# A change to a kernel

A Trainium2 kernel in Tile. Each change is traced through the code before it is run; then its result is given, and at the end why.

## The inputs

From the reference program:

~~~python
D_MODEL = 1024
BATCH = 1
SEQ = 512
DEPTH = 1
HEAD_DIM = 64
W_BR = D_MODEL // 2
N_BRANCH = 3
H_A = W_BR // HEAD_DIM
MOBA_BLOCK = 256
MOBA_TOPK = 3
MOBA_QCHUNK = 32
DIL_PAIRS = ((128, 1), (512, 4), (2048, 16))
N_DIL = len(DIL_PAIRS)
H_B = W_BR // HEAD_DIM
DIL_QCHUNK = 64
H_C = W_BR // HEAD_DIM
KV_C = 2
SWA_WINDOW = 128
N_BUCKETS = 32
REL_MAX_DIST = 2048
H_TOT = H_A + N_DIL * H_B + H_C
OFF_A = 0
OFF_B = H_A
OFF_C = H_A + N_DIL * H_B
EPS = 1e-6
NEG_INF = -1e30
SPLIT_SIZES = ([W_BR] * 4
               + [N_DIL * W_BR] * 3 + [W_BR]
               + [W_BR, KV_C * HEAD_DIM, KV_C * HEAD_DIM, W_BR]
               + [N_BRANCH * D_MODEL])
C_IN = int(sum(SPLIT_SIZES))
SPLIT_POINTS = [int(v) for v in np.cumsum(SPLIT_SIZES)[:-1]]
kernel_name = "hybrid_moba_dilated_swa_gated_trunk"
_drawn_inputs = setup_inputs
def setup_inputs(seed: int = 0) -> dict:
    key = jax.random.key(seed)
    ks = jax.random.split(key, 8)
    x = jax.random.normal(ks[0], (BATCH, SEQ, D_MODEL), jnp.float32)
    ln_g = 1.0 + 0.02 * jax.random.normal(ks[1], (DEPTH, D_MODEL), jnp.float32)
    w_in = jax.random.normal(ks[2], (DEPTH, D_MODEL, C_IN), jnp.float32) * D_MODEL ** -0.5
    qk_g = 1.0 + 0.02 * jax.random.normal(ks[3], (DEPTH, 6, HEAD_DIM), jnp.float32)
    sinks = 0.5 * jax.random.normal(ks[4], (DEPTH, H_C), jnp.float32)
    w_branch = jax.random.normal(ks[5], (DEPTH, N_BRANCH, W_BR, D_MODEL), jnp.float32) * W_BR ** -0.5
    w_out = jax.random.normal(ks[6], (DEPTH, D_MODEL, D_MODEL), jnp.float32) * D_MODEL ** -0.5
    rel_bias = 0.2 * jax.random.normal(ks[7], (H_TOT, N_BUCKETS), jnp.float32)
    return {"x": x, "ln_g": ln_g, "w_in": w_in, "qk_g": qk_g, "sinks": sinks,
            "w_branch": w_branch, "w_out": w_out, "rel_bias": rel_bias}
def setup_inputs(seed=0):
    import zlib
    import numpy as np
    out = dict(_drawn_inputs(seed))
    spreads = {}
    factors = {'ln_g': 8.0, 'qk_g': 8.0, 'sinks': 200.0, 'rel_bias': 3.859}
    for name, (base, spread) in spreads.items():
        noise = np.random.default_rng([zlib.crc32(name.encode()), seed]).standard_normal(out[name].shape)
        drawn = base * np.exp(spread * noise) if base else spread * noise
        out[name] = __import__('jax').numpy.asarray(drawn.astype(out[name].dtype))
    for name, factor in factors.items():
        out[name] = (out[name] * factor).astype(out[name].dtype)
    return out
~~~

## The kernel

This version passes the check below.

~~~python
import math
from contextlib import ExitStack
import numpy as np
import concourse.bass as bass
import concourse.tile as tile
from concourse import mybir
F32 = mybir.dt.float32
F32R = mybir.dt.float32r
AF = mybir.ActivationFunctionType
ALU = mybir.AluOpType
AX = mybir.AxisListType
PSUM = bass.MemoryType.PSUM
DRAM = bass.MemoryType.DRAM
S = 512
D = 1024
NT = 4
KT = 8
BIG = 1e30
EPS = 1e-6
WBUFS = 6
LBUFS = 4
KEEP = 2
UNITS = ("A0", "W0", "R0", "Z0", "A1", "W1", "R1", "Z1", "C0", "C1")
SPILL = [(k, h) for k in "ABC" for h in range(2) if UNITS.index(("Z" if k == "B" else k) + str(h)) < len(UNITS) - KEEP]
ORDER = "BAC"
LOEVERY = 4
RATION = {"A0": (48, 0.5), "W0": (48, 0.5), "W1": (48, 0.5), "C0": (8, 0.6), "C1": (0, 0.9)}
KINDS = ("A", "W", "C", "R", "Z")
SPAN = {
    "A": (640, 511, 1, 511),
    "W": (384, 255, 1, 128),
    "C": (384, 255, 1, 127),
    "R": (256, 127, 4, 508),
    "Z": (256, 127, 4, 508),
}
OFF = {}
_o = 0
for _k in KINDS:
    OFF[_k] = _o
    _o += SPAN[_k][0]
NOFF = _o
HEAD0 = {"A": 0, "W": 8, "R": 16, "Z": 24, "C": 32}
QA, KA, VA, GA = 0, 512, 1024, 1536
QB, KB, VB, GB = 2048, 3584, 5120, 6656
QC, KC, VC, GC = 7168, 7680, 7808, 7936
GL = 8448
def shape_constants():
    n_b, max_d = 32, 2048
    half = n_b // 2
    oh = np.zeros((32, NOFF), np.float32)
    mk = np.zeros((8, NOFF), np.float32)
    for k in KINDS:
        n, d0, step, dmax = SPAN[k]
        dist = (d0 - np.arange(n)) * step
        ok = (dist >= 0) & (dist <= dmax)
        if k == "Z":
            ok &= dist % 16 == 0
        dd = np.maximum(dist, 0)
        ratio = np.log(np.maximum(dd, 1).astype(np.float32) / np.float32(half)) / np.float32(
            math.log(max_d / half)
        )
        large = np.minimum(half + (ratio * np.float32(n_b - half)).astype(np.int32), n_b - 1)
        bucket = np.where(dd < half, dd, large)
        cols = OFF[k] + np.arange(n)
        oh[bucket[ok], cols[ok]] = -1.0
        mk[:, cols[~ok]] = BIG
    ident = np.zeros((128, 256), np.float32)
    ident[np.arange(128), np.arange(128)] = 1.0
    ident[np.arange(128), 255 - np.arange(128)] = 1.0
    em = np.zeros((128, 512), np.float32)
    for g in range(4):
        for h in range(8):
            em[32 * g + h, h * 64 : (h + 1) * 64] = 1.0
    oh = np.concatenate([oh, oh])
    return {"c_ident": ident, "c_onehot": oh, "c_mask": mk, "c_expand": em}
def perm_view(v, perm):
    if perm == "R":
        return v.rearrange("p (i r) -> p r i", r=4)
    return v.rearrange("p (t i) -> p t i", i=128)
def body(tc, x, ln_g, w_in, qk_g, sinks, w_branch, w_out, rel_bias, c_ident, c_onehot, c_mask, c_expand, out):
    nc = tc.nc
    V, A, G, T = nc.vector, nc.scalar, nc.gpsimd, nc.tensor
    x2 = x[0]
    out2 = out[0]
    win = w_in[0].rearrange("(k p) c -> p k c", p=128)
    wbr = w_branch[0].rearrange("i (k p) d -> i p k d", p=128)
    wou = w_out[0].rearrange("(k p) e -> p k e", p=128)
    top = ExitStack()
    with top:
        cp = top.enter_context(tc.tile_pool(name="const", bufs=1))
        wp = top.enter_context(tc.tile_pool(name="wts", bufs=WBUFS))
        dp = top.enter_context(tc.tile_pool(name="dscr", bufs=1, space=DRAM))
        idr = cp.tile([128, 256], F32, name="idr")
        ident, rev = idr[:, 0:128], idr[:, 128:256]
        xhi = cp.tile([128, KT, S], F32R, name="xhi")
        xlo = cp.tile([128, KT, S], F32R, name="xlo")
        emat = cp.tile([128, 512], F32R, name="emat")
        mhalf = cp.tile([128, 8], F32, name="mhalf")
        G.memset(mhalf, -0.5)
        warm = cp.tile([128, 8], F32, name="warm")
        A.activation(warm, mhalf, AF.Square)
        gn = cp.tile([128, 6], F32, name="gn")
        gq = cp.tile([128, 6], F32, name="gq")
        gqk = cp.tile([128, 6], F32, name="gqk")
        nsk = cp.tile([128, 8], F32, name="nsk")
        def split_hi(dst, src, eng=A):
            if eng is A:
                A.copy(dst, src)
            else:
                eng.tensor_copy(dst, src)
        def split_lo(dst, src, hi, eng=V):
            eng.tensor_tensor(dst, src, hi.bitcast(F32), ALU.subtract)
        def rsqrt(pool, src, n, inv, tag):
            v = pool.tile([128, n], F32, name="rv" + tag, tag="rv" + tag)
            V.tensor_scalar(v, src, inv, EPS, ALU.mult, ALU.add)
            r = pool.tile([128, n], F32, name="rr" + tag, tag="rr" + tag)
            G.tensor_tensor(r, v, mhalf[:, :n], ALU.pow)
            return r
        nw = [0]
        def load_w(pieces, kts, early=False):
            ncol = sum(n for n, _ in pieces)
            per = 1024 // ncol
            his, los = [], []
            for k0 in range(0, kts, per):
                w = wp.tile([128, per, ncol], F32, name="w32", tag="w32", bufs=LBUFS)
                o = 0
                for n, src in pieces:
                    nc.sync.dma_start(w[:, :, o : o + n], src(k0, k0 + per))
                    o += n
                hi = wp.tile([128, per, ncol], F32R, name="whi", tag="whi")
                lo = wp.tile([128, per, ncol], F32R, name="wlo", tag="wlo")
                nw[0] += 1
                split_hi(hi, w, V if early and nw[0] % 2 else A)
                split_lo(lo, w, hi, G if nw[0] % LOEVERY == 0 else V)
                his.append(hi)
                los.append(lo)
            return (lambda k: his[k // per][:, k % per]), (lambda k: los[k // per][:, k % per])
        def win_piece(c, n):
            return (n, lambda k0, k1: win[:, k0:k1, c : c + n])
        scr = dp.tile([8, NOFF], F32, name="scr")
        osp = dp.tile([len(SPILL), 128, 2, S], F32, name="osp")
        qkv = top.enter_context(tc.tile_pool(name="qkv", bufs=2))
        ps = top.enter_context(tc.tile_pool(name="ps", bufs=2, space=PSUM))
        def toep(h, kind, width):
            return bass.AP(scr.tensor, scr.offset + h * NOFF + OFF[kind], [[1, 128], [1, width]])
        def start_x():
            lrow = qkv.tile([1, D], F32, name="lrow", tag="vhi")
            nc.sync.dma_start(lrow, ln_g)
            ones = qkv.tile([1, 128], F32, name="ones", tag="sq", bufs=1)
            V.memset(ones, 1.0)
            lng = [ps.tile([128, 512], F32, name="lng", tag="po") for _ in range(2)]
            for g in range(2):
                T.matmul(lng[g], ones, lrow[:, g * 512 : g * 512 + 512], start=True, stop=True)
            xts = []
            def load_x(t):
                xt = qkv.tile([128, D], F32, name="xt", tag=("qhi", "qlo")[t % 2])
                nc.sync.dma_start(xt, x2[t * 128 : (t + 1) * 128, :])
                xts.append(xt)
            load_x(0)
            nc.sync.dma_start(idr, c_ident)
            for t in range(NT):
                if t == 1:
                    load_x(1)
                    w = loads(units[0], True)
                    load_x(2)
                    load_x(3)
                xt = xts[t]
                sq = qkv.tile([128, D], F32, name="xsq", tag="klo")
                ss = qkv.tile([128, 1], F32, name="xss", tag="xss")
                A.activation(sq, xt, AF.Square, accum_out=ss)
                r = rsqrt(qkv, ss, 1, 1.0 / D, "x")
                xn = qkv.tile([128, D], F32, name="xn", tag="khi")
                for g in range(2):
                    gs = slice(g * 512, g * 512 + 512)
                    V.scalar_tensor_tensor(xn[:, gs], xt[:, gs], r, lng[g], ALU.mult, ALU.mult)
                    pt = ps.tile([128, 4, 128], F32, name="pt", tag=("tr", "sc")[g])
                    for k in range(4):
                        T.transpose(pt[:, k], xn[:, (g * 4 + k) * 128 : (g * 4 + k + 1) * 128], ident)
                    dh = xhi[:, g * 4 : g * 4 + 4, t * 128 : (t + 1) * 128]
                    dl = xlo[:, g * 4 : g * 4 + 4, t * 128 : (t + 1) * 128]
                    split_hi(dh, pt)
                    split_lo(dl, pt, dh)
            return w
        def start_bias():
            rb = qkv.tile([64, 32], F32, name="rb", tag="qn", bufs=3)
            V.memset(rb, 0.0)
            nc.sync.dma_start(rb[:40, :], rel_bias)
            rp = ps.tile([32, 64], F32, name="rp", tag="sc")
            T.transpose(rp, rb, ident[:64, :64])
            rt = qkv.tile([64, 64], F32R, name="rt", tag="oraw", bufs=4)
            V.tensor_copy(rt[0:32], rp)
            split_lo(rt[32:64], rp, rt[0:32])
            for kinds in (("A", "W"), ("C", "R", "Z")):
                c0 = OFF[kinds[0]]
                n = sum(SPAN[k][0] for k in kinds)
                o32 = qkv.tile([64, 1024], F32, name="o32", tag="oraw", bufs=4)
                oh = qkv.tile([64, 1024], F32R, name="oh", tag="oraw", bufs=4)
                mk = qkv.tile([8, 1024], F32, name="mk", tag="oraw", bufs=4)
                fb = qkv.tile([8, 1024], F32, name="fb", tag="oraw", bufs=4)
                nc.sync.dma_start(o32[:, :n], c_onehot[:, c0 : c0 + n])
                G.tensor_copy(oh[:, :n], o32[:, :n])
                nc.sync.dma_start(mk[:, :n], c_mask[:, c0 : c0 + n])
                for k in kinds:
                    for c in range(0, SPAN[k][0], 512):
                        m = min(512, SPAN[k][0] - c)
                        o = OFF[k] + c - c0
                        pf = ps.tile([8, 512], F32, name="pf", tag="sc")
                        T.matmul(pf[:, :m], rt[:, HEAD0[k] : HEAD0[k] + 8], oh[:, o : o + m], start=True, stop=True)
                        V.tensor_tensor(fb[:, o : o + m], pf[:, :m], mk[:, o : o + m], ALU.add)
                nc.sync.dma_start(scr[:, c0 : c0 + n], fb[:, :n])
            e32 = qkv.tile([128, 512], F32, name="e32", tag="qn", bufs=3)
            nc.sync.dma_start(e32, c_expand)
            V.tensor_copy(emat, e32)
        def start_small():
            for h in range(2):
                nc.sync.dma_start(gn[h * 64 : (h + 1) * 64, :], qk_g[0].rearrange("g d -> d g"))
            V.tensor_scalar(gq, gn, -0.125, None, ALU.mult)
            V.tensor_tensor(gqk[:, 5:6], gq[:, 4:5], gn[:, 5:6], ALU.mult)
            sk = qkv.tile([128, 8], F32, name="sk", bufs=1)
            nc.sync.dma_start(sk, bass.AP(sinks.tensor, sinks.offset, [[0, 128], [1, 8]]))
            V.tensor_scalar(nsk, sk, -1.0, None, ALU.mult)
        def gate_cols(w, c, psum):
            whi, wlo = w
            for k in range(KT):
                a = whi(k)[:, c : c + 128]
                T.matmul(psum, a, xhi[:, k, :], start=(k == 0), stop=False)
                T.matmul(psum, a, xlo[:, k, :], start=False, stop=False)
                T.matmul(psum, wlo(k)[:, c : c + 128], xhi[:, k, :], start=False, stop=(k == KT - 1))
                yield
        tags_raw = ["klo", "vhi", "vlo", "khi", "qhi", "qlo"]
        raws = {}
        jobs = [("raw", br, c0) for br, c0 in ((b, {"A": GA, "B": GB, "C": GC}[b]) for b in ORDER)]
        for dh in range(2):
            for i in ["ABC".index(b) for b in ORDER]:
                jobs += [("gl", dh, i), ("br", dh, i)]
        jobs.append(("out", 0, 0))
        def job_load(n):
            if n >= len(jobs):
                return None
            ty, u, v = jobs[n]
            if ty == "raw":
                return load_w([win_piece(v, 512)], KT)
            if ty == "gl":
                return load_w([win_piece(GL + v * D + u * 512, 512)], KT)
            if ty == "br":
                return load_w([(512, lambda k0, k1: wbr[v, :, k0:k1, u * 512 : u * 512 + 512])], 4)
            return load_w([(1024, lambda k0, k1: wou[:, k0:k1, :])], KT)
        jw = {}
        def raw_columns():
            jw[0] = job_load(0)
            for n in range(3):
                br = jobs[n][1]
                jw[n + 1] = job_load(n + 1)
                for hf in range(2):
                    raw = qkv.tile([128, 2, S], F32, name="graw", tag=tags_raw[n * 2 + hf])
                    for p in range(2):
                        pj = ps.tile([128, 512], F32, name="pj", tag="pj")
                        yield from gate_cols(jw[n], (hf * 2 + p) * 128, pj)
                        A.copy(raw[:, p], pj)
                    raws[br, hf] = raw
        att = ExitStack()
        with att:
            at = att.enter_context(tc.tile_pool(name="att", bufs=2))
            zer = qkv.tile([128, 128], F32, name="zer", tag="qn", bufs=3)
            V.memset(zer, 0.0)
            revr = at.tile([128, 128], F32R, name="revr", bufs=1)
            identr = at.tile([128, 128], F32R, name="identr", bufs=1)
            ws = at.tile([128, NT, 192], F32R, name="ws", bufs=1)
            for c in range(0, 192, 32):
                G.tensor_copy(ws[:, :, c : c + 32], zer.rearrange("p (t c) -> p t c", t=NT))
            pthi = at.tile([128, 1664], F32R, name="pthi", bufs=1)
            ptlo = at.tile([128, 1664], F32R, name="ptlo", bufs=1)
            V.tensor_copy(pthi[:, 1408:1536], zer)
            V.tensor_copy(ptlo[:, 1408:1536], zer)
            def pair_tile(nm):
                return (
                    qkv.tile([128, 2, S], F32R, name=nm + "hi", tag=nm + "hi"),
                    qkv.tile([128, 2, S], F32R, name=nm + "lo", tag=nm + "lo"),
                )
            def full_tile(nm):
                return (qkv.tile([128, 2, S], F32, name=nm + "f", tag=nm + "hi"),)
            def v_tile():
                return (
                    qkv.tile([128, NT, 256], F32R, name="vhi", tag="vhi"),
                    qkv.tile([128, NT, 256], F32R, name="vlo", tag="vlo"),
                )
            def stack_queries(qn, dst, tsl):
                q3 = qn[:, :256].rearrange("p (h d) -> p h d", d=64)
                qs = qkv.tile([128, 4, 128], F32R, name="qs", tag="qn", bufs=3)
                V.tensor_copy(qs[:, :, 0:64], q3)
                V.tensor_tensor(qs[:, :, 64:128], q3, qs[:, :, 0:64].bitcast(F32), ALU.subtract)
                tr = ps.tile([128, 4, 128], F32R, name="tr", tag="tr")
                for h in range(4):
                    T.transpose(tr[:, h], qs[:, h], revr)
                tf = tr.bitcast(F32)
                for i in range(2):
                    A.copy(dst[i][:, :, tsl], tf[:, 2 * i : 2 * i + 2])
            def project(pieces, perm, w, qbuf=None):
                whi, wlo = w
                ncol = sum(p[2] for p in pieces)
                for t in range(NT):
                    tsl = slice(t * 128, (t + 1) * 128)
                    pj = ps.tile([128, 512], F32, name="pj", tag="pj")
                    for k in range(KT):
                        xh = perm_view(xhi[:, k, :], perm)[:, t]
                        xl = perm_view(xlo[:, k, :], perm)[:, t]
                        T.matmul(pj[:, :ncol], xh, whi(k), start=(k == 0), stop=False)
                        T.matmul(pj[:, :ncol], xh, wlo(k), start=False, stop=False)
                        T.matmul(pj[:, :ncol], xl, whi(k), start=False, stop=(k == KT - 1))
                        if k < KT - 1:
                            yield
                    n = sum(p[2] for p in pieces if p[0] in "qskK")
                    nh = n // 64
                    if n:
                        if qbuf is None:
                            qn = qkv.tile([128, 512], F32, name="qn", tag="qn", bufs=3)
                        else:
                            qn = qbuf[:, t]
                        A.copy(qn[:, :n], pj[:, :n])
                        sq = qkv.tile([128, 512], F32, name="sq", tag="sq", bufs=1)
                        A.activation(sq[:, :n], qn[:, :n], AF.Square)
                        ss = qkv.tile([128, 8], F32, name="ss", tag="ss")
                        V.tensor_reduce(
                            ss[:, :nh], sq[:, :n].rearrange("p (h d) -> p h d", d=64), AX.X, ALU.add
                        )
                        r = rsqrt(qkv, ss[:, :nh], nh, 1.0 / 64, str(nh))
                        q3 = qn.rearrange("p (h d) -> p h d", d=64)
                        nq = sum(p[2] for p in pieces if p[0] in "qsk") // 64
                        if nh > nq:
                            for dst, src in ((6, 5), (7, 5), (5, 4), (4, 4)):
                                V.tensor_tensor(
                                    q3[:, dst], q3[:, src], r[:, src : src + 1].broadcast_to([128, 64]), ALU.mult
                                )
                        V.tensor_tensor(
                            q3[:, :nq], q3[:, :nq], r[:, :nq].unsqueeze(2).broadcast_to([128, nq, 64]), ALU.mult
                        )
                    o = 0
                    for ty, dst, m, gc in pieces:
                        src = pj[:, o : o + m]
                        if ty == "v":
                            split_hi(dst[0][:, t, :m], src)
                            split_lo(dst[1][:, t, :m], src, dst[0][:, t, :m])
                        elif ty == "V":
                            for i in range(m // 128):
                                s3 = src[:, i * 128 : (i + 1) * 128].rearrange("p (h d) -> p h d", d=64)
                                d4 = dst[i][:, t].rearrange("p (h d) -> p h d", d=128)
                                split_hi(d4[:, :, 0:64], s3)
                                split_lo(d4[:, :, 64:128], s3, d4[:, :, 0:64])
                        else:
                            npair = 2
                            if ty == "s":
                                stack_queries(qn, dst, tsl)
                                o += m
                                continue
                            tr = ps.tile([128, 4, 128], F32, name="tr", tag="tr")
                            for p in range(npair):
                                T.transpose(tr[:, p], qn[:, o + p * 128 : o + p * 128 + 128], rev if ty == "q" else ident)
                            g = {"q": gq, "k": gn, "K": gqk}[ty][:, gc : gc + 1]
                            if len(dst) == 1:
                                A.activation(dst[0][:, :, tsl], tr[:, :npair], AF.Copy, scale=g)
                                o += m
                                continue
                            dh, dl = dst[0][:, :npair, tsl], dst[1][:, :npair, tsl]
                            A.activation(dh, tr[:, :npair], AF.Copy, scale=g)
                            V.scalar_tensor_tensor(dl, tr[:, :npair], g, dh.bitcast(F32), ALU.mult, ALU.subtract)
                        o += m
                    yield
            def mm3(o, lh, ll, rh, rl, first, last):
                T.matmul(o, lh, rh, start=first, stop=False, skip_group_check=True)
                T.matmul(o, lh, rl, start=False, stop=False, skip_group_check=True)
                return T.matmul(o, ll, rh, start=False, stop=last, skip_group_check=True)
            def strided(tl, c0, n, step):
                v = tl[:, c0 : c0 + 128]
                return bass.AP(v.tensor, v.offset, [list(v.ap[0]), [step, n], [1, 128]])
            last_exp = [None]
            def softmax_rows(lg, sc, bt, init, mcol, lcol):
                V.tensor_tensor_reduce(lg, sc, bt, 1.0, init, ALU.add, ALU.min, mcol)
                last_exp[0] = A.activation(lg, lg, AF.Exp, bias=mcol, scale=-1.0, accum_out=lcol)
            def natural_attention(kind, hf, u, stat, oraw):
                qh, ql, kh, kl, vh, vl = u
                for j in range(4):
                    h = hf * 4 + j
                    p, e = j // 2, j % 2
                    rows = slice(e * 64, e * 64 + 64)
                    bw = 512 if kind == "A" else 256
                    bt = at.tile([128, 512], F32, name="bt", tag="bt")
                    nc.sync.dma_start(bt[:, :bw], toep(h, kind, bw))
                    tr, pend, nb = None, [], 0
                    for t in range(NT):
                        k0 = 0 if kind == "A" else max(t - 1, 0)
                        nk = t - k0 + 1
                        w = nk * 128
                        wm = max(w, 256)
                        sc = ps.tile([128, 512], F32, name="sc", tag="sc")
                        qs = slice(t * 128, t * 128 + 128)
                        ks = slice(k0 * 128, k0 * 128 + wm)
                        if kind == "C":
                            qc = (qh, ql)[p]
                            T.matmul(sc[:, :wm], qc[:, e, qs], kh[:, hf, ks], start=True, stop=False)
                            pe = T.matmul(sc[:, :wm], qc[0:64, e, qs], kl[0:64, hf, ks], start=False, stop=True)
                        else:
                            pe = mm3(sc[:, :wm], qh[rows, p, qs], ql[rows, p, qs], kh[rows, p, ks], kl[rows, p, ks], True, True)
                        yield pe
                        lg = at.tile([128, 512], F32, name="lg", tag="lg")
                        lcol, mcol = stat(t, j)
                        softmax_rows(
                            lg[:, :w], sc[:, :w], bt[:, bw - w : bw],
                            nsk[:, h : h + 1] if kind == "C" else 3.0e38, mcol, lcol,
                        )
                        if tr is None:
                            tr, pend, nb = ps.tile([128, 4, 128], F32, name="tr", tag="tr"), [], 0
                        for b in range(nk):
                            pe = T.transpose(tr[:, nb + b], lg[:, b * 128 : (b + 1) * 128], rev)
                        yield pe
                        pend.append((t, k0, nk, nb))
                        nb += nk
                        nxt = (t + 2) if kind == "A" else 2
                        if t == NT - 1 or nb + nxt > 4:
                            for tt, kk, nn, bb in pend:
                                c0 = kk * 384 + tt * 128
                                if nn == 1:
                                    dh, dl, sp = pthi[:, c0 : c0 + 128], ptlo[:, c0 : c0 + 128], tr[:, bb]
                                else:
                                    dh, dl = strided(pthi, c0, nn, 384), strided(ptlo, c0, nn, 384)
                                    sp = tr[:, bb : bb + nn]
                                split_hi(dh, sp)
                                split_lo(dl, sp, dh)
                            tr = None
                    po = ps.tile([128, 512], F32, name="po", tag="po")
                    if kind == "A":
                        order = [(0, 0, 512), (1, 128, 512), (2, 256, 512), (3, 256, 512)]
                    else:
                        order = [(0, 0, 256), (1, 128, 384), (2, 256, 512), (3, 256, 512)]
                    vt, vc = (vh, hf) if kind == "C" else ((vh, vl)[p], e)
                    for ii, (kt, a, b) in enumerate(order):
                        c0 = kt * 384
                        for pt in (pthi, ptlo):
                            pe = T.matmul(
                                po[:, a:b], vt[:, kt, vc * 128 : vc * 128 + 128], pt[:, c0 + a : c0 + b],
                                start=(ii == 0 and pt is pthi), stop=(ii == 3 and pt is ptlo), skip_group_check=True,
                            )
                    A.copy(oraw[rows, p, :], po[64:128, :])
                    V.tensor_tensor(oraw[rows, p, :], po[0:64, :], oraw[rows, p, :], ALU.add)
                    yield pe
            def residue_attention(kind, hf, u, stat, oraw):
                qf, kf, vh, vl = u
                for p in range(2):
                    scs, bts = [], []
                    for e in range(2):
                        bt = at.tile([128, 512], F32, name="bt", tag="bt")
                        nc.sync.dma_start(bt[:, :128], toep(hf * 4 + p * 2 + e, kind, 128))
                        bts.append(bt[:, :128])
                        scs.append(ps.tile([128, NT, 128], F32, name="sc", tag="sc"))
                    for t in range(NT):
                        for e in range(2):
                            rows = slice(e * 64, e * 64 + 64)
                            qs = slice(t * 128, t * 128 + 128)
                            T.matmul(scs[e][:, t], qf[rows, p, qs], kf[rows, p, qs], start=True, stop=True)
                    for jj in range(2):
                        lg = at.tile([128, 512], F32, name="lg", tag="lg")
                        for e in range(2):
                            for j2 in range(2):
                                t = jj * 2 + j2
                                c = (j2 * 2 + e) * 128
                                lcol, mcol = stat(t, p * 2 + e)
                                softmax_rows(lg[:, c : c + 128], scs[e][:, t], bts[e], 3.0e38, mcol, lcol)
                        tr = ps.tile([128, 4, 128], F32, name="tr", tag="tr")
                        for b in range(4):
                            T.transpose(tr[:, b], lg[:, b * 128 : (b + 1) * 128], rev)
                        tf = tr.rearrange("p a b -> p (a b)")
                        dsl = slice(jj * 512, jj * 512 + 512) if jj == 0 else slice(512, 1024)
                        split_hi(pthi[:, dsl], tf)
                        split_lo(ptlo[:, dsl], tf, pthi[:, dsl])
                    for jj in range(2):
                        po = ps.tile([128, 2, 2, 128], F32, name="po", tag="po")
                        for j2 in range(2):
                            t = jj * 2 + j2
                            vs = slice(p * 128, p * 128 + 128)
                            mm3(
                                po[:, j2].rearrange("p a b -> p (a b)"), vh[:, t, vs], vl[:, t, vs],
                                pthi[:, t * 256 : t * 256 + 256], ptlo[:, t * 256 : t * 256 + 256], True, True,
                            )
                        for e in range(2):
                            rows = slice(e * 64, e * 64 + 64)
                            dst = perm_view(oraw[rows, p, :], "R")
                            A.copy(dst[:, jj * 2 : jj * 2 + 2], po[rows, :, e, :])
                    yield None
            def spread(vals, hf, order, use):
                ng = len(vals)
                for g, v in enumerate(vals):
                    c = 64 * g + hf * 4
                    h = ws[:, :, c : c + 4]
                    V.tensor_copy(h, v)
                    split_lo(ws[:, :, c + 32 : c + 36], v, h)
                wst = []
                for g0 in range(0, ng, 2):
                    n = 64 * min(2, ng - g0)
                    tr = ps.tile([128, NT, 128], F32R, name="trs", tag="po")
                    for t in range(NT):
                        T.transpose(tr[:n, t], ws[:, t, 64 * g0 : 64 * g0 + n], order)
                    wt = at.tile([128, S], F32R, name="wst", tag="wst", bufs=2)
                    V.tensor_copy(wt[:n], tr[:n].bitcast(F32).rearrange("p a b -> p (a b)"))
                    wst.append(wt)
                for p in range(2):
                    for g in range(ng):
                        rows = slice(64 * (g % 2), 64 * (g % 2) + 64)
                        pb = ps.tile([128, 512], F32, name="pb", tag="po")
                        es = emat[rows, (hf * 2 + p) * 128 : (hf * 2 + p + 1) * 128]
                        T.matmul(pb, es, wst[g // 2][rows, :], start=True, stop=True)
                        use(p, g, pb)
            def stat_tile(tag, bufs):
                st = at.tile([128, NT, 96], F32, name=tag, tag=tag, bufs=bufs)
                G.memset(st, 0.0)
                return st
            def stat_fn(sl, sm, hf, g):
                def f(t, j):
                    c = 32 * g + hf * 4 + j
                    return sl[:, t, c : c + 1], sm[:, t, c : c + 1]
                return f
            def oraw_tile():
                return qkv.tile([128, 2, S], F32, name="oraw", tag="oraw", bufs=4)
            units = [(k, int(h), max("WRZ".find(k), 0)) for k, h in UNITS]
            def loads(unit, early=False):
                kind, hf, gi = unit
                c = hf * 256
                if kind == "C":
                    if hf == 0:
                        return [load_w([win_piece(QC, 256), win_piece(KC, 256)], KT)]
                    return [load_w([win_piece(QC + 256, 256)], KT)]
                if kind == "A":
                    q, k, v = QA, KA, VA
                else:
                    q, k, v = QB + gi * 512, KB + gi * 512, VB + gi * 512
                return [load_w([win_piece(q + c, 256), win_piece(k + c, 256)], KT, early), load_w([win_piece(v + c, 256)], KT)]
            osum = {}
            def finish(br, hf, o):
                if (br, hf) in SPILL:
                    nc.sync.dma_start(osp[SPILL.index((br, hf))], o)
                else:
                    osum[br, hf] = o
            bstate = {}
            cstate = {}
            uq = {}
            def unit_project(ui, ws):
                kind, hf, gi = units[ui]
                perm = "R" if kind in "RZ" else "N"
                if kind == "C":
                    q = pair_tile("q")
                    if hf == 0:
                        cstate["k"], cstate["v"] = pair_tile("k"), v_tile()
                        pieces = [("s", q, 256, 4), ("K", cstate["k"], 128, 5), ("V", cstate["v"], 128, 0)]
                        qb = None
                    else:
                        pieces = [("s", q, 256, 4)]
                        qb = qkv.tile([128, NT, 256], F32, name="qb", tag="khi")
                    uq[ui] = q + cstate["k"] + cstate["v"]
                    yield from project(pieces, perm, ws[0], qb)
                else:
                    gc = 0 if kind == "A" else 2
                    mk_ = full_tile if kind in "RZ" else pair_tile
                    q, k, v = mk_("q"), mk_("k"), v_tile()
                    uq[ui] = q + k + v
                    yield from project([("q", q, 256, gc), ("k", k, 256, gc + 1)], perm, ws[0])
                    yield from project([("v" if kind in "RZ" else "V", v, 256, 0)], perm, ws[1])
            def run(gen):
                for _ in gen:
                    pass
            fill = iter(())
            for ui, (kind, hf, gi) in enumerate(units):
                if ui == 0:
                    wnext = start_x()
                    start_small()
                    V.tensor_copy(revr, rev)
                    V.tensor_copy(identr, ident)
                if ui not in uq:
                    run(unit_project(ui, wnext))
                    if ui == 0:
                        start_bias()
                    wnext = loads(units[ui + 1]) if ui + 1 < len(units) else None
                u = uq[ui]
                oraw = oraw_tile()
                if kind in "WRZ":
                    if len(bstate.get("o", {})) % 3 == 0:
                        bstate["st"] = (stat_tile("sl", 2), stat_tile("sm", 1))
                        bstate["o"] = {}
                    sl, sm = bstate["st"]
                    bstate["o"][gi] = oraw
                else:
                    sl = stat_tile("sl", 2)
                    sm = sl[:, :, 32:]
                stat = stat_fn(sl, sm, hf, gi)
                steps = (residue_attention if kind in "RZ" else natural_attention)(kind, hf, u, stat, oraw)
                name = kind + str(hf)
                if name in RATION:
                    ahead, share = RATION[name]
                    if name == "C0":
                        run(unit_project(ui + 1, wnext))
                        fill = raw_columns()
                    elif name != "C1":
                        fill = unit_project(ui + 1, wnext)
                    for _ in range(ahead):
                        next(fill, None)
                    got = 0.0
                    for pe in steps:
                        got += share
                        with tc.issue_after(pe.ins):
                            while got >= 1:
                                next(fill, None)
                                got -= 1
                    if name != "C0":
                        run(fill)
                    if name[0] != "C":
                        wnext = loads(units[ui + 2]) if ui + 2 < len(units) else None
                else:
                    run(steps)
                if kind in "AC":
                    l = sl[:, :, hf * 4 : hf * 4 + 4]
                    if kind == "C":
                        ex = at.tile([128, NT, 4], F32, name="ex", tag="ex")
                        nb = nsk[:, hf * 4 : hf * 4 + 4].unsqueeze(1).broadcast_to([128, NT, 4])
                        V.tensor_tensor(ex, sm[:, :, hf * 4 : hf * 4 + 4], nb, ALU.subtract)
                        last_exp[0] = A.activation(ex, ex, AF.Exp)
                        V.tensor_tensor(l, l, ex, ALU.add)
                    V.reciprocal(l, l)
                    spread([l], hf, revr, lambda p, g, pb: V.tensor_tensor(oraw[:, p], oraw[:, p], pb, ALU.mult))
                    finish(kind, hf, oraw)
                elif len(bstate["o"]) == 3:
                    for s_ in (sl, sm):
                        tr = ps.tile([96, NT, 128], F32, name="trs", tag="po")
                        for t in range(NT):
                            T.transpose(tr[:, t], s_[:, t], rev)
                        un = at.tile([96, S], F32, name="un", tag="bt")
                        for g, pm in enumerate("NRR"):
                            rows = slice(32 * g, 32 * g + 32)
                            A.copy(perm_view(un[rows, :], pm), tr[rows])
                        tb = ps.tile([128, NT, 96], F32, name="trb", tag="po")
                        for t in range(NT):
                            T.transpose(tb[:, t], un[:, t * 128 : (t + 1) * 128], ident[:96, :96])
                        V.tensor_copy(s_, tb)
                    ln, mn = sl, sm
                    cs = [slice(32 * g + hf * 4, 32 * g + hf * 4 + 4) for g in range(3)]
                    mm = at.tile([128, NT, 4], F32, name="mm", tag="mm")
                    den = at.tile([128, NT, 4], F32, name="den", tag="den")
                    tmp = at.tile([128, NT, 4], F32, name="tmp", tag="tmp")
                    V.tensor_tensor(mm, mn[:, :, cs[0]], mn[:, :, cs[1]], ALU.min)
                    V.tensor_tensor(mm, mm, mn[:, :, cs[2]], ALU.min)
                    for g in range(3):
                        V.tensor_tensor(mn[:, :, cs[g]], mm, mn[:, :, cs[g]], ALU.subtract)
                        last_exp[0] = A.activation(mn[:, :, cs[g]], mn[:, :, cs[g]], AF.Exp)
                        if g == 0:
                            V.tensor_tensor(den, ln[:, :, cs[g]], mn[:, :, cs[g]], ALU.mult)
                        else:
                            V.tensor_tensor(tmp, ln[:, :, cs[g]], mn[:, :, cs[g]], ALU.mult)
                            V.tensor_tensor(den, den, tmp, ALU.add)
                    V.reciprocal(den, den)
                    for g in range(3):
                        V.tensor_tensor(mn[:, :, cs[g]], mn[:, :, cs[g]], den, ALU.mult)
                    og = bstate["o"]
                    def use(p, g, pb, og=og):
                        V.tensor_tensor(og[g][:, p], og[g][:, p], pb, ALU.mult)
                        if g:
                            G.tensor_tensor(og[0][:, p], og[0][:, p], og[g][:, p], ALU.add)
                    spread([mn[:, :, cs[g]] for g in range(3)], hf, identr, use)
                    finish("B", hf, og[0])
        gp = top.enter_context(tc.tile_pool(name="gate", bufs=2, reuse_waits="tile"))
        bhi, blo = {}, {}
        if not raws:
            for _ in raw_columns():
                pass
        slots = ["qhi", "qlo", "khi", "klo", "vhi", "vlo", "qhi", "qlo", "khi", "klo", "vhi", None]
        with tc.issue_after(last_exp[0].ins):
            for br in ORDER:
                for hf in range(2):
                    raw = raws[br, hf]
                    if (br, hf) in SPILL:
                        o = qkv.tile([128, 2, S], F32, name="oback", tag="oraw", bufs=4)
                        nc.sync.dma_start(o, osp[SPILL.index((br, hf))])
                    else:
                        o = osum[br, hf]
                    for p in range(2):
                        sg = gp.tile([128, S], F32, name="sg", tag="gsg", bufs=4)
                        A.activation(sg, raw[:, p], AF.Sigmoid)
                        G.tensor_tensor(sg, sg, raw[:, p], ALU.mult)
                        V.tensor_tensor(o[:, p], sg, o[:, p], ALU.mult)
                    parts = []
                    for _ in range(2):
                        tag = slots.pop(0)
                        if tag:
                            parts.append(qkv.tile([128, 2, S], F32R, name="bp", tag=tag))
                        else:
                            parts.append(gp.tile([128, 2, S], F32R, name="bp", tag="bp", bufs=1))
                    split_hi(parts[0], o)
                    split_lo(parts[1], o, parts[0])
                    bhi["ABC".index(br), hf], blo["ABC".index(br), hf] = parts
        wnext = jw[3]
        mhi, mlo = [], []
        for n in range(3, len(jobs) - 1):
            ty, dh, i = jobs[n]
            w, wnext = wnext, job_load(n + 1)
            if ty == "gl":
                if i == "ABC".index(ORDER[0]):
                    mg = gp.tile([128, 4, S], F32, name="mg", bufs=1)
                sgs = []
                for dc in range(4):
                    pj = ps.tile([128, 512], F32, name="pj", tag="pj")
                    for _ in gate_cols(w, dc * 128, pj):
                        pass
                    sg = gp.tile([128, S], F32, name="gsg", tag="gsg", bufs=4)
                    A.activation(sg, pj, AF.Sigmoid)
                    sgs.append(sg)
            else:
                for dc in range(4):
                    po = ps.tile([128, 512], F32, name="po", tag="po")
                    for k in range(4):
                        a = w[0](k)[:, dc * 128 : dc * 128 + 128]
                        bh, bl = bhi[i, k // 2][:, k % 2], blo[i, k // 2][:, k % 2]
                        T.matmul(po, a, bh, start=(k == 0), stop=False)
                        T.matmul(po, a, bl, start=False, stop=False)
                        T.matmul(po, w[1](k)[:, dc * 128 : dc * 128 + 128], bh, start=False, stop=(k == 3))
                    if i == "ABC".index(ORDER[0]):
                        V.tensor_tensor(mg[:, dc], po, sgs[dc], ALU.mult)
                    else:
                        V.tensor_tensor(sgs[dc], po, sgs[dc], ALU.mult)
                        V.tensor_tensor(mg[:, dc], mg[:, dc], sgs[dc], ALU.add)
                    if i == "ABC".index(ORDER[2]):
                        if dc % 2 == 0:
                            for lst in (mhi, mlo):
                                pool, tag, nb = (gp, "mx", 4) if len(lst) >= 2 else (qkv, "oraw", 4)
                                lst.append(pool.tile([128, 2, S], F32R, name="mm", tag=tag, bufs=nb))
                        split_hi(mhi[-1][:, dc % 2], mg[:, dc])
                        split_lo(mlo[-1][:, dc % 2], mg[:, dc], mhi[-1][:, dc % 2])
        tags_ps = ["pj", "pj", "tr", "tr", "sc", "sc", "po", "po"]
        acc = [ps.tile([128, 512], F32, name="acc", tag=tags_ps[i]) for i in range(8)]
        wo = wnext
        def out_mm(k, t):
            tsl = slice(t * 128, (t + 1) * 128)
            for part, ws in ((mhi, (0, 1)), (mlo, (0,))):
                for e in range(2):
                    es = slice(e * 512, e * 512 + 512)
                    for q in ws:
                        T.matmul(
                            acc[t * 2 + e], part[k // 2][:, k % 2, tsl], wo[q](k)[:, es],
                            start=(k == 0 and q == 0 and part is mhi), stop=(k == KT - 1 and part is mlo),
                        )
        for k in range(KT - 2):
            for t in range(NT):
                out_mm(k, t)
        for t in range(NT):
            for k in range(KT - 2, KT):
                out_mm(k, t)
        for t in range(NT):
            xr = qkv.tile([128, D], F32, name="xr", tag=("qhi", "qlo")[t % 2])
            nc.sync.dma_start(xr, x2[t * 128 : (t + 1) * 128, :])
            for e in range(2):
                es = slice(e * 512, e * 512 + 512)
                V.tensor_tensor(xr[:, es], acc[t * 2 + e], xr[:, es], ALU.add)
                nc.sync.dma_start(out2[t * 128 : (t + 1) * 128, es], xr[:, es])
_INS = ["x", "ln_g", "w_in", "qk_g", "sinks", "w_branch", "w_out", "rel_bias"]
def kernel(**inputs):
    import concourse.bacc as _bacc
    import concourse.tile as _tile
    from concourse.bass_utils import run_bass_kernel_spmd as _run
    nc = _bacc.Bacc("TRN2", target_bir_lowering=False, num_devices=1)
    arrays, args = {}, []
    src = {n: inputs[n] for n in _INS}
    src.update(shape_constants())
    for name, a in src.items():
        a = np.ascontiguousarray(a)
        arrays[f"in_{name}"] = a
        args.append(nc.dram_tensor(f"in_{name}", a.shape, mybir.dt.from_np(a.dtype), kind="ExternalInput").ap())
    args.append(nc.dram_tensor("out_0", (1, S, D), F32, kind="ExternalOutput").ap())
    with _tile.TileContext(nc, schedule_with_timeline_sim=True) as tc:
        body(tc, *args)
    r = _run(nc, [arrays], core_ids=[0])
    return r.results[0]["out_0"]
~~~

## The check

Each version is built for the chip and then run in the instruction-level simulator with its race detector on. The run must end, and the outputs must be finite and agree with the reference within bounds. A version can fail by a data race, a semaphore race, a deadlock, NaN or inf, wrong values, a read of memory that it has not written, or a refusal by the build. The simulator fills memory that was never written with NaN and refuses most reads of bytes that still belong to an earlier tile. Tile gives a tile its slot at its first write; tiles of one tag take their slots in the order in which the code first writes them, while other ready work may be reordered; a deadlock over slots is found when the kernel is built.

## Change 1, to the kernel above

~~~diff
--- before.py
+++ after.py
@@ -24,7 +24,7 @@
 SPILL = [(k, h) for k in "ABC" for h in range(2) if UNITS.index(("Z" if k == "B" else k) + str(h)) < len(UNITS) - KEEP]
 ORDER = "BAC"
 LOEVERY = 4
-RATION = {"A0": (48, 0.5), "W0": (48, 0.5), "W1": (48, 0.5), "C0": (8, 0.6), "C1": (0, 0.9)}
+RATION = {"A0": (52, 0.5), "W0": (52, 0.5), "W1": (52, 0.5), "C0": (8, 0.6), "C1": (0, 0.9)}
 KINDS = ("A", "W", "C", "R", "Z")
 SPAN = {
     "A": (640, 511, 1, 511),
@@ -131,7 +131,7 @@
                 lo = wp.tile([128, per, ncol], F32R, name="wlo", tag="wlo")
                 nw[0] += 1
                 split_hi(hi, w, V if early and nw[0] % 2 else A)
-                split_lo(lo, w, hi, G if nw[0] % LOEVERY == 0 else V)
+                split_lo(lo, w, hi, G if nw[0] % (2 if early else LOEVERY) == 0 else V)
                 his.append(hi)
                 los.append(lo)
             return (lambda k: his[k // per][:, k % per]), (lambda k: los[k // per][:, k % per])
@@ -667,9 +667,9 @@
         if not raws:
             for _ in raw_columns():
                 pass
-        slots = ["qhi", "qlo", "khi", "klo", "vhi", "vlo", "qhi", "qlo", "khi", "klo", "vhi", None]
-        with tc.issue_after(last_exp[0].ins):
-            for br in ORDER:
+        slots = ["qhi", "qlo", "khi", "klo", "vhi", "vlo", "klo", "vhi", "vlo", "khi", "qhi", None]
+        def silu(br):
+            with tc.issue_after(last_exp[0].ins):
                 for hf in range(2):
                     raw = raws[br, hf]
                     if (br, hf) in SPILL:
@@ -698,6 +698,8 @@
             ty, dh, i = jobs[n]
             w, wnext = wnext, job_load(n + 1)
             if ty == "gl":
+                if dh == 0:
+                    silu("ABC"[i])
                 if i == "ABC".index(ORDER[0]):
                     mg = gp.tile([128, 4, S], F32, name="mg", bufs=1)
                 sgs = []
~~~

### Trace

1. The hunks in order.
- `RATION`: the `ahead` count of A0, W0 and W1 goes from 48 to 52. It touches the PSUM tag `pj` and the interleaving of `unit_project`.
- `load_w`: for `early` loads, `split_lo` goes to G when `nw[0]` is even. It touches `w32`, `whi`, `wlo`.
- `slots`: the last six tags become klo, vhi, vlo, khi, qhi, None.
- The silu block becomes `silu(br)`, with `issue_after` inside it.
- The job loop calls `silu("ABC"[i])` at each `gl` job of `dh == 0`. It touches `gsg`, `oraw`, `bp` and the q/k/v tags.

2. `ahead`. `project` yields 7 times in the k loop and once after, so 8 per `t`, 32 per projection, 64 per A/W/R unit. With 48, q/k finish and v stands after t=1. With 52, v's t=2 has its `pj` open with k=0..3 issued. Can that group be broken? During the steps only the fill allocates `pj`. Attention uses `sc`, `tr` and `po`, which are other tiles and so other banks, so no foreign `start=True` clears its bits; the Trainium skill's PSUM page limits that clear to the output's own bank. `share` 0.5 already stops inside groups.

3. Does the fill run out properly? A0 gives 4×(4·2+1)=36 steps, 18 advances for the 12 remaining; `next(fill, None)` tolerates exhaustion and `run(fill)` follows. W0 and W1 have the same 36 steps. The fill's slots: W0 takes the second `qhi` beside A0's; R0 needs A0's, whose readers are all earlier in the code. The `tr` uses of projection lie within the first 32 yields, so none is added beside attention's. Closed.

4. `split_lo` on G. Only the first q/k load of unit 0 has `early=True`: ncol 512, per=2, k0=0,2,4,6, so nw=1..4. Values 2 and 4 go to G; formerly 4 alone did. For nw=2, `split_hi(hi, w, V if early and nw[0] % 2 else A)` writes `hi` on A, then G reads `w` and `hi.bitcast(F32)` and writes `lo`, all SBUF. Is PSUM involved? No; the skill bars GPSIMD from PSUM only. These are tracked tiles, so the cross-engine read gets a wait. The v load passes no `early` and keeps `LOEVERY`.

5. Who holds the tags at the gate? `tags_raw` puts raw B on klo, vhi; raw A on vlo, khi; raw C on qhi, qlo. Each tag has two slots, the other being freed by C1's end (its q, or C's shared k/v) or already free.
- B hf0: qhi, qlo take C1's q slots. B hf1: khi, klo take the non-raw slots.
- A hf0: vhi, vlo take C's v slots. A hf1: klo, vhi need raw B hf0 and raw B hf1, read in `silu("B")`.
- C hf0: vlo, khi need raw A hf0 and hf1, read in `silu("A")`.
- C hf1: qhi needs raw C hf0, read one iteration earlier; None gives `bp`.
Had the old list stayed, A hf1's qhi would have needed raw C hf0, read only in `silu("C")`, after br A. The new list removes that wait. No tag gets a third live tile.

6. `gsg`, four slots shared by silu and gates. Order of first writes: 4 silu B, 4 gates B, 4 silu A, 4 gates A, 4 silu C, 4 gates C, then dh=1. Gates B wait for silu B's products. Silu A waits for gates B, consumed in br B by `V.tensor_tensor(mg[:, dc], po, sgs[dc], ALU.mult)`. Does br B need anything of silu A? It reads `bhi[i, ...]` with i=1 only, filled by `silu("B")`. The same holds for A and C. No cycle.

7. `oraw`, four slots. `SPILL` holds units with index below 8: A0, A1, Z0, Z1. C0 and C1 stay in two slots until `silu("C")`; oback B hf0 and hf1 use the other two, and A's reuse them after B's `split_lo`. The four `mhi`/`mlo` tiles come at br C dh=0, after `silu("C")`, when all four are freeing. `osp` is written by `finish` before.

8. Weights: job 4 needs 2 `whi` slots beside job 3's 4, six in all. Job 5's four wait for gl B's matmuls, which wait on silu B through `gsg` only. The job order is unchanged.

9. Names: `silu` closes over `raws`, `osum`, `slots`, `bhi`, `blo`, all bound. The `gl` order at dh=0 is B, A, C, matching the `slots` pops; dh=1 reuses the entries. `last_exp[0]` is final after the attention loop. Final `xr` on qhi/qlo waits for bp B, bp C and raw C, whose readers precede it. gp's tags and sizes are unchanged.

10. Weighing: no fault found. The riskiest new access is the `gsg` and bp slot reuse across deferred silus, closed by `silu("ABC"[i])` standing before the gates of its own branch and by the reordered `slots`. Arithmetic is unchanged, so a pass is forecast.

Verdict before the run: it passes the check (chance of passing: 92 in 100).

### Result

The version passed the check.

## Why change 1 passed

A near version deadlocked:

~~~text
DeadlockException: Deadlock detected!
Tile bp_6294 (needed by I-6296, InstTensorCopy from kernel.py::108) is waiting for a slot of tag 'qhi' of pool 'qkv' (bufs=2); all of that tag's slots are held by bp_6051, graw_5899.
Tile sg_6502 (needed by I-6503, InstActivation from kernel.py::682) is waiting for a slot of tag 'gsg' of pool 'gate' (bufs=4); all of that tag's slots are held by gsg_6323, gsg_6350, gsg_6377, gsg_6404.
[cut]
~~~

From that version to this one:

~~~diff
--- before.py
+++ after.py
@@ -668,5 +668,5 @@
             for _ in raw_columns():
                 pass
-        slots = ["qhi", "qlo", "khi", "klo", "vhi", "vlo", "qhi", "qlo", "khi", "klo", "vhi", None]
+        slots = ["qhi", "qlo", "khi", "klo", "vhi", "vlo", "klo", "vhi", "vlo", "khi", "qhi", None]
         def silu(br):
             with tc.issue_after(last_exp[0].ins):
~~~

The place most likely to break is A's second half inside the deferred `silu`. Its two `bp` tiles each need a third tile of a two-slot `qkv` tag, so one holder must already be finished with. The new `slots` line gives them klo and vhi. Those tags are held by raw B hf0 with a B `bp`, and by raw B hf1 with an A `bp`. Both raw B tiles are last read in `silu("B")`, which comes earlier, so a slot always frees.

The near version keeps the old list, so that pop is qhi. Its message names the holders: `bp_6051`, by the pop order B hf0's first part, and `graw_5899`, by `tags_raw` raw C hf0. Raw C is read only in `silu("C")`. The Sigmoid there, I-6503, waits for a `gsg` slot, and all four are held by `gsg_6323` to `gsg_6404`, most likely the gates of A. Those are released by A's `br` job, which reads `bhi[i, k // 2]`, including the unwritten `bp_6294`. That closes the cycle.

The deciding rule comes from the code and the message together: a slot is freed only when its holder's last access, read or write, has finished, and for at least one of the tag's holders that access must not depend on the tile waiting for the slot.

On a chip. No chip run of this version is shown, and a pass in the simulator leaves that open.

The trace in hindsight. The forecast was right. Step 5 decided it: it ran the pops tag by tag, and stated that with the old list "A hf1's qhi would have needed raw C hf0, read only in `silu("C")`", which is the first wait in the near version's message. Step 6 supplied the other half, the four-slot `gsg` order. Recounted: 64 yields per filled unit, 36 attention steps in A0, `nw` 1 to 4 in the early load, four `gsg` tiles per `silu`, four `oraw` tiles at C's `dh=0` job. The pass settles the doubts on `ahead` 52, the subtraction moved to G, and the `oraw` and weight slots, for the build and the simulator only.

To carry over. When a block that fills tagged slots is split and deferred between jobs sharing another small tag, list for each new tile its tag's current holders, and check that the last reader of the one to be freed comes before any job that needs the new tile.
